# A change to a kernel

A Trainium2 kernel in Tile. Each change is traced through the code before it is run; then its result is given, and at the end why.

## The reference

~~~python
import numpy as np
def setup_inputs():
    batch, m, k, n = 16, 512, 1024, 768
    return {
        "x": np.random.randn(batch, m, k).astype(np.float32),
        "weight": np.random.randn(k, n).astype(np.float32),
        "scale": np.float32(0.1),
        "add_value": np.random.randn(batch, m, n).astype(np.float32),
    }
def reference(x: np.ndarray, weight: np.ndarray, scale: float,
              add_value: np.ndarray) -> np.ndarray:
    return (scale * np.matmul(x, weight) + add_value).astype(np.float32)
import numpy as _np_drawn
_drawn = setup_inputs
def setup_inputs():
    _np_drawn.random.seed(67363958)
    return _drawn()
~~~

## The kernel

This version passes the check below.

~~~python
import dataclasses
from contextlib import ExitStack
import concourse.bass as bass
import concourse.tile as tile
from concourse import mybir
from concourse._compat import with_exitstack
P = 128
G = 8
R = 16
X_SLOTS = 16
A_SLOTS = 32
CUT = 512
MM_BUFS = 4
XT_TILES = 4
VA_BUFS = 2
MOVE = 4
AHEAD = 4
HALF_BLOCK, PAST, SYNC_AT = 64, 4, 4
STREAM = [
    ("w", 0, 4), ("w", 4, 4), ("a", 0, 8),
    ("x", 8, 8), ("a", 8, 8), ("x", 16, 8), ("a", 16, 16), ("x", 24, 8),
    ("x", 32, 8), ("a+", 16, 16), ("o", 0, 8), ("o", 9, 6), ("a", 32, 8), ("x", 40, 8),
    ("a", 40, 8), ("x", 48, 8), ("o", 16, 8), ("o", 24, 8), ("a", 48, 8), ("x", 56, 4),
    ("x", 60, 4), ("a", 56, 8), ("o", 32, 16), ("o", 48, 12),
    ("o", 60, 4),
]
FIRST, ENDING = (0, 8), 48
PAIR, TURN_AT = slice(8, 16, 7), 2
BY_POOL = [(122, 6), (0, 98), (98, 24)]
@with_exitstack
def kernel_body(
    ctx: ExitStack,
    tc: tile.TileContext,
    x: bass.AP,
    weight: bass.AP,
    scale: float,
    add_value: bass.AP,
    out: bass.AP,
):
    nc = tc.nc
    bf16 = mybir.dt.bfloat16
    fp32 = mybir.dt.float32
    x_f = x.flatten_outer_dims()
    add_f = add_value.flatten_outer_dims()
    out_f = out.flatten_outer_dims()
    M, K = x_f.shape
    _, N = weight.shape
    T = M // P
    KC = K // (2 * P)
    KJ = 2 * KC
    x_v = x_f.rearrange("(g p t) k -> p g t k", p=P, t=R)
    add_v = add_f.rearrange("(g p t) n -> p g t n", p=P, t=R)
    out_v = out_f.rearrange("(g p t) n -> p g t n", p=P, t=R)
    w_v = weight.rearrange("(c p r) n -> p c (r n)", p=P, r=2)
    def rows(view, s, n):
        assert s // R == (s + n - 1) // R
        return view[:, s // R, s % R:s % R + n, :]
    psum = ctx.enter_context(
        tc.tile_pool(name="psum", bufs=1, space=bass.MemoryType.PSUM))
    xs = nc.alloc_sbuf_tensor("xs", [P, X_SLOTS, K], fp32).ap()
    const = ctx.enter_context(tc.tile_pool(name="const", bufs=1))
    ao = const.tile([P, A_SLOTS, N], fp32, name="ao")
    w_bf = const.tile([P, KJ, N], bf16, name="w_bf")
    va = [const.tile([P, MOVE * KC, 4, 64], bf16, name=f"va{i}") for i in range(VA_BUFS)]
    xt = const.tile([P, XT_TILES, KC, P], fp32, name="xt")
    mm = psum.tile([P, MM_BUFS, 1024], fp32, name="mm")
    end_sem = nc.alloc_semaphore("ending")
    w_sem = [tc.alloc_semaphore(f"w{i}") for i in range(2)]
    x_sem = [tc.alloc_semaphore(f"x{i}") for i in range(X_SLOTS // MOVE)]
    a_sem = tc.alloc_semaphore("a")
    o_sem = [tc.alloc_semaphore(f"o{i}") for i in range(2)]
    aside_sem = tc.alloc_semaphore("aside")
    by_act, by_pool, pool_go, turned, casts, done, made = (
        tc.alloc_semaphore(name)
        for name in ("by_act", "by_pool", "pool_go", "turned", "casts", "done", "made"))
    TURNED = MOVE * VA_BUFS
    MADE = TURNED + 2 + MM_BUFS - 2
    W_AT = A_SLOTS - KJ
    def slot(t):
        return t % A_SLOTS
    def store_pair(eng, p, n):
        assert PAIR.stop <= R and PAIR.stop <= A_SLOTS
        eng.dma_start(out_v[p:p + n, 0, PAIR, :], ao[p:p + n, PAIR, :], single_packet=True).then_inc(aside_sem, 16)
    def sync_engine(eng):
        groups, stores, known = 0, [], {}
        def need(sem, value):
            if known.get(sem, 0) < value:
                eng.wait_ge(sem, value)
                known[sem] = value
        for at, (op, s, n) in enumerate(STREAM):
            if at == SYNC_AT:
                eng.addr_align(HALF_BLOCK, offset=PAST, max_nops=0)
            last = s + n - 1
            if op == "w":
                dst = ao[:, W_AT + s:W_AT + s + n, :].rearrange("p (c r) n -> p c (r n)", r=2)
                move, sem = eng.dma_start(dst, w_v[:, s // 2:(s + n) // 2, :]), w_sem[s // 4]
            elif op == "x":
                k = s % X_SLOTS
                if last >= X_SLOTS:
                    moved = 8 * (last + 1 - X_SLOTS) // MOVE
                    need(by_act, moved)
                    need(by_pool, moved)
                move = eng.dma_start(xs[:, k:k + n, :], rows(x_v, s, n))
                sem = x_sem[k // MOVE]
            elif op == "a":
                if groups:
                    need(a_sem, 16 * groups)
                if last == A_SLOTS - 1:
                    need(casts, KJ)
                if s <= PAIR.start + A_SLOTS <= last:
                    need(aside_sem, 16 * len(BY_POOL))
                if s >= A_SLOTS:
                    i = next(j for j, (a, b) in enumerate(stores) if a <= last - 1 - A_SLOTS < a + b)
                    need(o_sem[i % 2], 16 * (i // 2 + 1))
                move = eng.dma_start(ao[:, slot(s):slot(s) + n, :], rows(add_v, s, n))
                sem = a_sem
                groups += 1
            elif op == "a+":
                need(a_sem, 16 * groups)
                eng.sem_inc(a_sem, 16 * (n // G - 1))
                groups += n // G - 1
                continue
            else:
                i = len(stores)
                if i > 1:
                    need(o_sem[i % 2], 16 * (i // 2))
                need(made, MADE + last + 1)
                move = eng.dma_start(rows(out_v, s, n), ao[:, slot(s):slot(s) + n, :])
                sem = o_sem[i % 2] if s < ENDING else end_sem
                stores.append((s, n))
            move.then_inc(sem, 16)
            if op == "x" and n == 2 * MOVE:
                eng.sem_inc(x_sem[k // MOVE + 1], 16)
    def mover(eng, copy, parity, count, go=None, first=0, turns=T // X_SLOTS):
        if go is None:
            eng.preload_act_table(mybir.ActivationFunctionType.Copy)
        with eng.Fori(16 * (first + 1), 16 * (first + turns) + 1, 16) as i:
            for q in range(X_SLOTS // MOVE):
                eng.wait_ge(x_sem[q], i)
                eng.wait_ge(turned, i + (4 * q - 12) if q < 3 else i)
                if go is not None:
                    eng.sem_inc(go, 1)
                k = MOVE * q
                src = xs[:, k:k + MOVE, :].rearrange("p i (c b k) -> p (i c) b k", b=4, k=64)
                for a in (parity, parity + 2):
                    for b in range(4):
                        copy(va[q % VA_BUFS][32 * b:32 * b + 32, :, a, :],
                             src[32 * a:32 * a + 32, :, b, :]).then_inc(count, 1)
    def vector_engine(eng):
        ao_g = ao.rearrange("p (g t) n -> p g t n", t=G)
        def cast_w(s, n):
            eng.wait_ge(w_sem[s // 4], 16)
            eng.tensor_copy(w_bf[:, s:s + n, :], ao[:, W_AT + s:W_AT + s + n, :]).then_inc(casts, n)
        def turn(move, half, moves=None):
            if half == 0:
                eng.wait_ge(by_act, moves)
                eng.wait_ge(by_pool, moves)
            q = 2 * half * KC
            eng.transpose(
                xt[:, 2 * half:2 * half + 2, :, :].rearrange("p i c m -> p (i c m)"),
                va[move % VA_BUFS][:, q:q + 2 * KC, :, :].bitcast(fp32).rearrange("p c a k -> p (c a k)"),
            ).then_inc(turned, 2)
        def finish(pair, at, products):
            eng.wait_ge(done, products)
            a = ao_g[:, at, 2 * pair:2 * pair + 2, :]
            q = 2 * (pair % 2)
            eng.scalar_tensor_tensor(
                a, mm[:, q:q + 2, 0:N], float(scale), a,
                op0=mybir.AluOpType.mult, op1=mybir.AluOpType.add).then_inc(made, 2)
        def group(i, at, last):
            eng.wait_ge(a_sem, i)
            for p in range(4):
                finish(p, at, i + (4 * p - 12) if p < 3 else i)
                if p < 2 or not last:
                    turn(1 if p < 2 else 0, p % 2, i + 8 if p == 2 else i)
        cast_w(0, 4)
        cast_w(4, 4)
        turn(0, 0, 8)
        turn(0, 1)
        with eng.Fori(16, 2 * T, 16) as i:
            group(i, bass.ds((i // 16 + A_SLOTS // G - 1) % (A_SLOTS // G), 1), False)
        s = slot(T - G) // G
        group(2 * T, slice(s, s + 1), True)
    def product(eng, acc, x_j, w_j, j):
        eng.ldweights(x_j, tile_position=(0, 0))
        for n0, n1 in ((0, CUT), (CUT, N)):
            m = eng.add_instruction(mybir.InstMatmult(
                start_tensor_calc=(j == 0), stop_tensor_calc=(j == KJ - 1),
                tile_size=(P, P), tile_position=(0, 0), ldweights=False,
                name=nc.get_next_instruction_name(), engine=eng.engine,
                ins=[eng.lower_ap(w_j[:, n0:n1]), eng.lower_ap(x_j, for_matmul_weights=True)],
                outs=[eng.lower_ap(acc[:, n0:n1])]))
        return m
    def tensor_engine(eng):
        eng.sem_inc(x_sem[1], 16)
        eng.sem_inc(turned, TURNED)
        eng.sem_inc(made, MADE)
        eng.wait_ge(casts, KJ)
        with eng.Fori(TURNED + 2, TURNED + 2 + T, XT_TILES) as i:
            for q in range(XT_TILES):
                if q % 2 == 0:
                    eng.wait_ge(turned, i + q if q else i)
                    eng.wait_ge(made, i + q if q else i)
                for j in range(KJ):
                    x2 = xt[:, q, j // 2, :].bitcast(bf16).rearrange("p (m r) -> p r m", r=2)
                    m = product(eng, mm[:, q, :], x2[:, j % 2, :], w_bf[:, j, :], j)
                if q % 2:
                    m.then_inc(done, 4)
    for eng in (nc.scalar, nc.vector):
        eng.addr_align(HALF_BLOCK, offset=PAST, max_nops=0)
    s, n = FIRST
    place = dataclasses.replace(xs[:, s:s + n, :], dep_tracking_offset=P * X_SLOTS * K)
    first = nc.sync.dma_start(place, rows(x_v, s, n))
    first.then_inc(x_sem[0], 16)
    tc.no_tile_sem_insts.add(first.ins.name)
    with tc.tile_critical(no_gpsimd_drain=True):
        sync_engine(nc.sync)
        mover(nc.scalar, nc.scalar.copy, 0, by_act)
        mover(nc.gpsimd, nc.gpsimd.tensor_copy, 1, by_pool, pool_go, 0, TURN_AT)
        nc.gpsimd.wait_ge(made, MADE + PAIR.stop)
        for p, n in BY_POOL:
            store_pair(nc.gpsimd, p, n)
        nc.gpsimd.addr_align(HALF_BLOCK, offset=PAST, max_nops=0)
        mover(nc.gpsimd, nc.gpsimd.tensor_copy, 1, by_pool, pool_go, TURN_AT, T // X_SLOTS - TURN_AT)
        vector_engine(nc.vector)
        tensor_engine(nc.tensor)
    ctx.close()
    tc.close()
    tc.compile()
    ending = 16 * sum(op == "o" and s >= ENDING for op, s, n in STREAM)
    nc.sync.wait_ge(end_sem, ending).then_inc(end_sem, -ending)
_INS = ['x', 'weight', 'scale', 'add_value']
_OUTS = [((16, 512, 768), 'float32')]
_NUMBERS = {'scale': 0.10000000149011612}
def kernel(**inputs):
    import numpy as _np
    import concourse.bacc as _bacc
    import concourse.tile as _tile
    from concourse import mybir as _mybir
    from concourse.bass_utils import run_bass_kernel_spmd as _run
    nc = _bacc.Bacc("TRN2", target_bir_lowering=False, num_devices=1)
    arrays, args = {}, []
    for name in _INS:
        if name in _NUMBERS:
            args.append(_NUMBERS[name])
            continue
        a = _np.ascontiguousarray(inputs[name])
        if a.dtype.kind in "iu":
            a = a.astype(_np.int64)
        arrays[f"in_{name}_dram"] = a
        args.append(nc.dram_tensor(f"in_{name}_dram", a.shape, _mybir.dt.from_np(a.dtype), kind="ExternalInput").ap())
    for i, (shape, dtype) in enumerate(_OUTS):
        dt = _mybir.dt.from_np(_np.dtype(dtype))
        args.append(nc.dram_tensor(f"out_{i}_dram", shape, dt, kind="ExternalOutput").ap())
    with _tile.TileContext(nc) as tc:
        kernel_body(tc, *args)
    r = _run(nc, [arrays], core_ids=[0])
    got = tuple(r.results[0][f"out_{i}_dram"] for i in range(len(_OUTS)))
    return got[0]
~~~

## The check

Each version is built for the chip and then run in the instruction-level simulator with its race detector on. The run must end, and the outputs must be finite and agree with the reference within bounds. A version can fail by a data race, a semaphore race, a deadlock, NaN or inf, wrong values, a read of memory that it has not written, or a refusal by the build. The simulator fills memory that was never written with NaN and refuses most reads of bytes that still belong to an earlier tile. Tile gives a tile its slot at its first write; tiles of one tag take their slots in the order in which the code first writes them, while other ready work may be reordered; a deadlock over slots is found when the kernel is built.

## Change 1, to the kernel above

~~~diff
--- before.py
+++ after.py
@@ -15,9 +15,9 @@
 VA_BUFS = 2
 MOVE = 4
 AHEAD = 4
-HALF_BLOCK, PAST, SYNC_AT = 64, 4, 4
+HALF_BLOCK, PAST, SYNC_AT = 64, 4, 2
 STREAM = [
-    ("w", 0, 4), ("w", 4, 4), ("a", 0, 8),
+    ("a", 0, 8),
     ("x", 8, 8), ("a", 8, 8), ("x", 16, 8), ("a", 16, 16), ("x", 24, 8),
     ("x", 32, 8), ("a+", 16, 16), ("o", 0, 8), ("o", 9, 6), ("a", 32, 8), ("x", 40, 8),
     ("a", 40, 8), ("x", 48, 8), ("o", 16, 8), ("o", 24, 8), ("a", 48, 8), ("x", 56, 4),
@@ -81,6 +81,10 @@
     def store_pair(eng, p, n):
         assert PAIR.stop <= R and PAIR.stop <= A_SLOTS
         eng.dma_start(out_v[p:p + n, 0, PAIR, :], ao[p:p + n, PAIR, :], single_packet=True).then_inc(aside_sem, 16)
+    def load_weight(eng):
+        for s in (0, 4):
+            dst = ao[:, W_AT + s:W_AT + s + 4, :].rearrange("p (c r) n -> p c (r n)", r=2)
+            eng.dma_start(dst, w_v[:, s // 2:s // 2 + 2, :], single_packet=True).then_inc(w_sem[s // 4], 16)
     def sync_engine(eng):
         groups, stores, known = 0, [], {}
         def need(sem, value):
@@ -91,10 +95,7 @@
             if at == SYNC_AT:
                 eng.addr_align(HALF_BLOCK, offset=PAST, max_nops=0)
             last = s + n - 1
-            if op == "w":
-                dst = ao[:, W_AT + s:W_AT + s + n, :].rearrange("p (c r) n -> p c (r n)", r=2)
-                move, sem = eng.dma_start(dst, w_v[:, s // 2:(s + n) // 2, :]), w_sem[s // 4]
-            elif op == "x":
+            if op == "x":
                 k = s % X_SLOTS
                 if last >= X_SLOTS:
                     moved = 8 * (last + 1 - X_SLOTS) // MOVE
@@ -216,6 +217,8 @@
     with tc.tile_critical(no_gpsimd_drain=True):
         sync_engine(nc.sync)
         mover(nc.scalar, nc.scalar.copy, 0, by_act)
+        nc.gpsimd.wait_ge(x_sem[0], 1)
+        load_weight(nc.gpsimd)
         mover(nc.gpsimd, nc.gpsimd.tensor_copy, 1, by_pool, pool_go, 0, TURN_AT)
         nc.gpsimd.wait_ge(made, MADE + PAIR.stop)
         for p, n in BY_POOL:
~~~

### Trace

1. The diff, hunk by hunk.
- Hunk 1: `SYNC_AT` goes from 4 to 2, and the two `"w"` entries leave `STREAM`. This touches the sync queue's order and the place of `addr_align`.
- Hunk 2: new `load_weight(eng)`, two DMAs from `w_v` into `ao` slots 24..27 and 28..31, with `single_packet=True`, each adding 16 to `w_sem[0]` or `w_sem[1]`.
- Hunk 3: the `"w"` branch leaves `sync_engine`.
- Hunk 4: GpSimd runs `nc.gpsimd.wait_ge(x_sem[0], 1)`, then `load_weight`, ahead of its first `mover`.

2. `SYNC_AT`. In the old list, index 3 is `("x", 8, 8)` and index 4 is `("a", 8, 8)`. With two entries gone, index 2 is `("a", 8, 8)`. The alignment point stays before the same entry, with two fewer DMAs ahead of it. The call carries `max_nops=0`, and its code is not printed. Whether a changed instruction count matters to it cannot be read from these lines, and the Trainium skill does not say. It touches no buffer and no semaphore.

3. Waits removed with the `"w"` branch. The branch held no `need` call. The shared tail `move.then_inc(sem, 16)` gave `w_sem[s // 4]` its 16, and `load_weight` now gives the same 16 once per semaphore. `groups`, `stores` and `known` were never changed by a `"w"` entry, so every later `need` value is as before.

4. Shapes. K = 1024, `KC` = 4, `KJ` = 8, `W_AT` = 24. `w_v` is [128, 4, 1536].
- s = 0: `dst` is `ao[:, 24:28, :]` viewed as [128, 2, 1536], and the source is `w_v[:, 0:2, :]`.
- s = 4: `ao[:, 28:32, :]` and `w_v[:, 2:4, :]`.
- The old slice `s // 2:(s + n) // 2` with n = 4 gives 0:2 and 2:4, the same ranges.

Both sides are fp32, so nothing is cast. The route is DRAM to SBUF, which a GpSimd-issued DMA may take. Each transfer has 128 partitions with 6144-byte runs on the DRAM side. On `single_packet=True` the Trainium skill gives only a packet's preferred size and a ceiling of 64 descriptors. `store_pair` uses the flag on GpSimd with 98 partitions of two 3072-byte runs. No printed line refuses the flag on a load, and the builder's test for it is not printed.

5. Are the weight bytes ordered? `cast_w` reads them after `eng.wait_ge(w_sem[s // 4], 16)`. The Trainium skill, DMA: Bandwidth & Descriptors, states that the full 16 means all data has landed, and it warns against two DMAs in flight on one semaphore. Each `w_sem` has one DMA. The next writer of slots 24..31 is `("a", 16, 16)`, whose `last` = 31 triggers `need(casts, KJ)`. `casts` reaches 8 only after both casts, and each cast follows its load. The first `group` trip, i = 16, has `at` = (1 + 3) % 4 = 0, so it does not touch slots 24..31. The `ao` accesses are closed by `w_sem` and `casts`.

6. Who increments `x_sem[0]`? The list is:
- `first.then_inc(x_sem[0], 16)`, a 128-partition DMA issued before the critical section;
- `("x", 16, 8)`, with k = 0;
- `("x", 32, 8)` and `("x", 48, 8)`.

The values run 16, 32, 48, 64. The movers wait for i = 16, 32, 48, 64. The second increment sits behind `need(by_pool, moved)` with `moved` = 8·(23 + 1 − 16)//4 = 16. GpSimd reaches 16 on `by_pool` only after q = 0 and q = 1 of its first trip, both later in its stream than the new wait. So no DMA other than `first` can raise `x_sem[0]` while GpSimd stands at that wait.

7. What meets `wait_ge(x_sem[0], 1)`? The same DMA page explains that the 16 arrives as separate increments of 1, one from each DMA engine as its share lands. With 128 partitions k = 16, so all sixteen come from engines that finish independently. Its rule for kernel authors is to wait on a DMA semaphore for multiples of 16. A threshold of 1 is not a value the semaphore rests at when the increments are counted whole: it goes 0, then 16. The wait is met by whichever of the sixteen engines finishes first, and fifteen increments are still outstanding when it passes. Every other wait on a DMA semaphore in the kernel is a multiple of 16, for example `need(a_sem, 16 * groups)`, `need(o_sem[i % 2], 16 * (i // 2))`, `wait_ge(w_sem[s // 4], 16)`, `wait_ge(x_sem[q], i)`. The new line is the only partial one. It fits the description of a wait that different increments can meet.

8. Does anything make the partial wait whole? `first` is issued outside `tile_critical`. Its destination is given `dep_tracking_offset=P * X_SLOTS * K`, and it is added to `tc.no_tile_sem_insts`. By their names, both lines keep Tile from placing its own wait on that DMA, so nothing printed shows `first` complete when the section starts. No earlier GpSimd instruction waits for 16. The wait for 16 comes afterwards, in `mover`, so the partial wait stands as written on every schedule.

9. Does data depend on the partial wait? `load_weight` reads `w_v` and writes `ao`, while `first` writes `xs`. The GpSimd `mover` still executes `eng.wait_ge(x_sem[q], i)` with q = 0 and i = 16 before its first copy. The new wait only delays the weight load, and no byte is read early because of it.

10. Deadlock? `first` has no wait, so `x_sem[0]` rises and the loads issue.
- TensorE adds 16 to `x_sem[1]` and 8 to `turned` before `wait_ge(casts, KJ)`.
- The movers at i = 16 need `turned` ≥ 4 for q = 0 and ≥ 8 for q = 1, both met by the 8.
- VectorE casts once `w_sem` arrives, then runs `turn(0, 0, 8)`.
- Sync passes `("a", 0, 8)`, `("x", 8, 8)` and `("a", 8, 8)`, waits for 16 on `by_act` and `by_pool`, then waits for `casts`.

GpSimd's loads wait on none of these, so no cycle forms. A VectorE operation holding the shared port only delays descriptor writing.

11. Weighing. Values, shapes and data ordering are unchanged, and progress holds. Two points rest on unprinted builder code, `max_nops=0` and `single_packet=True` on a load, and neither shows a refusal in the printed lines. The fault that the printed lines do show is `wait_ge(x_sem[0], 1)` against a DMA increment of 16. It is met at the very start of the run, on every schedule. The doubt is whether the detector counts one DMA's 16 as a single event and accepts any threshold up to it, in which case the version would pass. The forecast is a semaphore race on `x_sem[0]`.

Verdict before the run: it fails with a semaphore race (chance of passing: 40 in 100).

### Result

The version failed with a semaphore race.

~~~text
SemaphoreRace: Pool (I-192) waits for semaphore $103 x0 >= 1, which can be met part-way through SP (I-69) (incremented it to 16): on hardware the wait may pass before all of it has landed.
~~~

## Trying a fix

Step 7 found this fault: Pool's `nc.gpsimd.wait_ge(x_sem[0], 1)` is the message's x0 >= 1, and SP's increment to 16 is `first.then_inc(x_sem[0], 16)`. The repair has to supply the whole count as threshold, 16, which keeps the weight load behind `first`.

~~~diff
--- before.py
+++ after.py
@@ -218,5 +218,5 @@
         sync_engine(nc.sync)
         mover(nc.scalar, nc.scalar.copy, 0, by_act)
-        nc.gpsimd.wait_ge(x_sem[0], 1)
+        nc.gpsimd.wait_ge(x_sem[0], 16)
         load_weight(nc.gpsimd)
         mover(nc.gpsimd, nc.gpsimd.tensor_copy, 1, by_pool, pool_go, 0, TURN_AT)
~~~

A threshold of 16 counts the whole of `first`, and the next increment of `x_sem[0]` follows `need(by_pool, moved)` with `moved` = 16, which Pool reaches only after this wait. `first` waits for nothing, so no deadlock forms. The casts still wait for each `w_sem` and the add load for `casts`. The remaining risk is unprinted builder code, `single_packet=True` on a load and `max_nops=0` with a changed instruction count; it weighs little, since the failing version was built and ran up to the race message. Chance of passing: 88 in 100.

The patched version passed the check.

The run confirms that a threshold of 16 clears the race, and that the check accepts the loads as written; the patched version was not run on a chip. The patch cures the fault and keeps the change: GpSimd still issues the weight loads, paced by `first`. It gives up their overlap with the last shares of `first`. No other place needs mending.

## Why change 1 failed

The rule comes from the Trainium skill, DMA: Bandwidth & Descriptors: only the full 16 means that all of a DMA's data has landed. Before the change, the waits on `x_sem[0]` were the movers' whole counts.

By the code, only the checker objects: `load_weight` touches no byte of `xs`, and GpSimd's first copy still follows the wait for 16 in `mover`. On a chip: not run.

The trace in hindsight. The forecast was right. Step 7 decided it, and step 6 holds: no other DMA could raise `x_sem[0]` at that point. The fifteen outstanding increments in step 7 are the most that can be missing when the wait passes; fewer, or none, are missing if Pool reaches the wait later. Steps 2 and 4 rested on builder code that is not printed, and step 8 inferred from names what `dep_tracking_offset` and `tc.no_tile_sem_insts` do. The result settles the doubt in step 11: the detector rejects a threshold part-way through one DMA's 16. The patched version keeps `SYNC_AT` at 2 with `max_nops=0` and `single_packet=True` on the loads, so the build accepts both. The runs showed no second fault.

To carry over. When a change adds a wait on a semaphore that a DMA increments, check that the threshold is a whole multiple of 16 matching that DMA's completion, even where the wait only paces another transfer and guards no data.
